# A change to a kernel

A Trainium2 kernel in raw Bass. Each change is traced through the code before it is run; then its result is given, and at the end why.

## The inputs

From the reference program:

~~~python
D_MODEL = 1024
BATCH = 1
SEQ = 512
DEPTH = 1
N_MIXERS = 3
EPS = 1e-6
ATTN_GROUPS = ((128, 1), (512, 4), (2048, 16))
ATTN_N_GROUPS = len(ATTN_GROUPS)
ATTN_HEADS_PER_GROUP = 8
ATTN_HEAD_DIM = 64
ATTN_BLOCK = 128
ATTN_GROUP_WIDTH = ATTN_HEADS_PER_GROUP * ATTN_HEAD_DIM
ATTN_IN_WIDTH = ATTN_N_GROUPS * 3 * ATTN_GROUP_WIDTH
CONV_CHANNELS = D_MODEL
CONV_WIDTH = 31
HGRN_EXPAND = 128
HGRN_HEADS = D_MODEL // HGRN_EXPAND
HGRN_KEY_DIM = HGRN_HEADS * HGRN_EXPAND
HGRN_HEAD_V = D_MODEL // HGRN_HEADS
HGRN_VALUE_DIM = HGRN_HEADS * HGRN_HEAD_V
HGRN_CHUNK = 64
FFN_HIDDEN = 2816
FFN_CONV_WIDTH = 3
N_ATTN_LAYERS = len(range(0, DEPTH, N_MIXERS))
N_CONV_LAYERS = len(range(1, DEPTH, N_MIXERS))
N_HGRN_LAYERS = len(range(2, DEPTH, N_MIXERS))
MEM_LEN = 256
BLOCK = 128
WINDOW = 128
DA_HEADS = 8
DA_HEAD_DIM = 64
DA_V_DIM = 2 * DA_HEAD_DIM
WA_HEADS = 16
WA_KV_HEADS = 4
WA_HEAD_DIM = 64
XA_HEADS = 4
XA_HEAD_DIM = 256
N_BRANCH = 3
IN_W = sum(IN_WIDTHS)
def setup_inputs(seed=0):
    out = dict(first_inputs(seed))
    for name, value in second_inputs(seed + 1).items():
        if name != "x":
            out[name + "_2"] = value
    return out
def setup_inputs(seed=0):
    import zlib
    import numpy as np
    out = dict(_drawn_inputs(seed))
    spreads = {}
    factors = {'mixer_norm': 5.975,
     'ffn_norm': 2.765,
     'attn_q_gain': 8.0,
     'attn_k_gain': 8.0,
     'mem_norm_g_2': 8.0,
     'da_lambda_q1_2': 2.908,
     'da_subln_g_2': 21.504,
     'wa_sink_2': 64.0,
     'ffn_conv_b': 5.329,
     'da_lambda_k2_2': 5.722,
     'w_wa_o_2': 5.561,
     'ffn_norm_g_2': 8.0,
     'w_router_2': 2.784,
     'w_exp_gate_2': 2.791}
    for name, (base, spread) in spreads.items():
        noise = np.random.default_rng([zlib.crc32(name.encode()), seed]).standard_normal(out[name].shape)
        drawn = base * np.exp(spread * noise) if base else spread * noise
        out[name] = __import__('jax').numpy.asarray(drawn.astype(out[name].dtype))
    for name, factor in factors.items():
        out[name] = (out[name] * factor).astype(out[name].dtype)
    return out
~~~

## The kernel

This version passes the check below. Parts that the changes do not touch are left out, as marked.

~~~python
import concourse.bass as bass
from concourse import mybir
from contextlib import ExitStack
S, D, P = 512, 1024, 128
TT, KT = S // P, D // P
EPS = 1e-6
NEG = -1e30
GROUPS, HEADS1, DH = 3, 8, 64
GW = HEADS1 * DH
FH, FB = 2816, 2816 // P
MEM = 256
DA_H, WA_H, WA_KV, XA_H, NB = 8, 16, 4, 4, 3
NE, CAP, FE = 16, 64, 2048
# ... lines 14 to 20 stand in the diff
_at = 0
for _n, _w in (("daq", 1024), ("dak", 1024), ("dav", 1024), ("waq", 1024), ("wak", 256),
               ("wav", 256), ("xaq", 1024), ("gate", 3072)):
    COL[_n] = _at
    _at += _w
MIXG, FFNG, ATTG, MEMG, FFN2G, CB, CW = 0, 8, 16, 24, 32, 40, 84
QG, KG, SUBG, NVEC = 216, 219, 222, 223
NORM_TILES = [TT, MEM // P, TT, TT, TT]
WA_KB = [[0, 1], [0, 1, 2], [1, 2, 3], [2, 3]]
WA_UNIT = [[(i, 2 * qh + i // 2, kb) for i in range(4) for kb in WA_KB[2 * qh + i // 2]] for qh in range(2)]
def da_slope(h):
    return 2.0 ** (-8.0 * (h + 1) / DA_H)
def wa_slope(h):
    return 2.0 ** (-8.0 * (h + 1) / WA_H)
def build(nc, I, out):
# ... lines 36 to 38 left out
    with ctx:
        def sb(name, shape, dt=f32):
            return ctx.enter_context(nc.sbuf_tensor(name, shape, dt))
        def sem(name):
            return ctx.enter_context(nc.semaphore(name))
        def place(t, words):
            return t, nc.sbuf_base - 4 * words
        ring, ring_at = place(sb("ring", [P, NS, SLOT]), NS * SLOT)
        x = sb("x", [P, TT, D])
        hT, hT_at = place(sb("hT", [P, KT, S]), KT * S)
        arena, arena_at = place(sb("arena", [P, ARENA]), ARENA)
        one = sb("one", [P, 1])
# ... lines 51 to 57 stand in the diff
        ssq = sb("ssq", [P, TT])
        rstd = sb("rstd", [P, TT])
        stat = sb("stat", [P, GROUPS, TT, 2, HEADS1])
        class_of = sb("class_of", [P, 4])
        sink = sb("sink", [P, WA_H])
        nsink = sb("nsink", [P, WA_H])
        lamsc = sb("lamsc", [P, 4])
        mx = sb("mx", [P, 2, 4])
        nmx = sb("nmx", [P, 2, 4])
        lsum = sb("lsum", [P, 2, 4])
        esink = sb("esink", [P, 2, 4])
        rl = sb("rl", [P, 2, 4])
        ps = ctx.enter_context(nc.psum_tensor("ps", [P, 8, 512], f32))
        nm1, l1 = stat[:, :, :, 0, :], stat[:, :, :, 1, :]
        def ar(off, *shape):
            n = 1
            for s in shape:
                n *= s
            v = arena[:, off:off + n]
            if len(shape) == 2:
                v = v.rearrange("p (a b) -> p a b", a=shape[0])
            elif len(shape) == 3:
                v = v.rearrange("p (a b c) -> p a b c", a=shape[0], b=shape[1])
            return v
        def part(name, base, off, *shape):
            return nc.alloc_sbuf_tensor_at(name, [P, *shape], f32r, offset=base + 4 * off)[:]
        w_hi = part("w_hi", ring_at, RS * SLOT, 2, HALF)
        w_lo = part("w_lo", ring_at, RS * SLOT + 2 * HALF, 2, HALF)
        h_hi = part("h_hi", hT_at, 0, KT, S)
        h_lo = part("h_lo", ring_at, RS * SLOT + 4 * HALF, KT, S)
        oT_hi = part("oT_hi", arena_at, 0, 4, S)
        oT_lo = part("oT_lo", arena_at, 2048, 4, S)
        act_hi = part("act_hi", arena_at, 0, FB, S)
        act_lo = part("act_lo", arena_at, 13312, FB, S)
        mem_hi = part("mem_hi", arena_at, 25856, KT, MEM)
        mem_lo = part("mem_lo", arena_at, 27904, KT, MEM)
        br_hi = part("br_hi", arena_at, 4096, KT, S)
# ... lines 95 to 100 stand in the diff
        mask = ar(18432, 4, 256)
        sm = ar(19456, 3, 512)
        pt1 = ar(20992, 2, 512)
        sq = ar(22016, 2, 512)
        rt = ar(23040, 4, 512)
        token_of = ar(25088, S)
        m2i = arena[:, 25600:25856].bitcast(i32)
        xn0, junk0 = ar(6144, TT, D), ar(10240, D)
        memt = ar(11264, 2, D)
        mk_new, mv_new = ar(6144, KT, MEM), ar(8192, 2, D)
        oT = ar(10240, 4, S)
# ... lines 112 to 118 stand in the diff
        vrow = ar(0, 4, P)
        xn = ar(19968, TT, D)
        junk = ar(24064, D)
        junk2 = ar(24576, D)
        cg = ar(11264, 2, S)
        cu = ar(12288, 2, S)
        da_q, da_k, da_v = ar(23040, KT, S), ar(14848, KT, S), ar(18944, TT, D)
        o_raw = o_da = da_k
        da_e = ar(4096, 3, 4, S)
        da_pt = ar(10240, 2, 4, 256)
        wdist = ar(12288, 384)
        dist = ar(30208, 896)
        dtmp = ar(14336, 896)
        lamv = ar(10240, 4, 64)
        wa_q, wa_k, wa_v = ar(0, KT, S), ar(27136, WA_KV, S), ar(29184, TT, 256)
# ... lines 134 to 140 stand in the diff
        xa_pt = ar(29184, 4, S)
        merged = ar(23040, KT, S)
        sg = ar(12288, 4, S)
        h2 = ar(0, TT, D)
        xeT = ar(8192, KT, P)
        act_e = [ar(9216, FT, CAP), ar(25600, FT, CAP)]
        Y = ar(10240, D)
        act_tok = ar(11264, FE // 2)
        sg_e = ar(12288, FE)
# ... lines 150 to 196 left out
        consts, masks_done, m2i_ready, m2_ready = sem("consts"), sem("masks_done"), sem("m2i_ready"), sem("m2_ready")
# ... lines 198 to 203 left out
        r_ps, rowd, rowexp, coef_done, bc_ps, bc_done = (sem(n) for n in ("r_ps", "rowd", "rowexp", "coef_done", "bc_ps", "bc_done"))
# ... lines 205 to 212 left out
        on_sq, on_ps, on_rt, on_rr, on_done = (sem(n) for n in ("on_sq", "on_ps", "on_rt", "on_rr", "on_done"))
# ... lines 214 to 241 left out
        def fill_ended(fill, u, part):
            job = fill[u][part] if u >= 0 else ()
# ... lines 244 to 276 left out
        for g in range(GROUPS):
# ... lines 278 to 284 left out
        by_act = list(range(stage["mem_v"] + 2, len(halves) + 2))
# ... lines 286 to 304 left out
        by_act += range(stage["f1"] + 2, stage["f2"] + 10)
# ... lines 306 to 318 left out
        for g in range(GROUPS):
            for p in range(HEADS1 // 2):
# ... lines 321 to 326 left out
        def fills(g):
            if g + 1 < GROUPS:
                todo = [("v", 2 * m + i, part) for m in range(2) for part in range(2) for i in range(2)]
# ... lines 330 to 335 left out
        FILL = [fills(g) for g in range(GROUPS)]
# ... lines 337 to 414 left out
        def _(pool):
            n = [0]
            def link(ins):
                n[0] += 1
                ins.then_inc(pool_c, 1)
                pool.wait_ge(pool_c, n[0])
            at = [0]
            def split(n):
                for i in range(at[0], n):
# ... lines 424 to 428 left out
                    by_pool = i + 1 - sum(a <= i for a in by_act)
                    w = view(ring[:, c % RS, :])
                    hi, lo = (v[:, i % 2, :].rearrange("p (k n) -> p k n", k=w.shape[1]) for v in (w_hi, w_lo))
                    if i in by_act:
                        pool.wait_ge(w_highA, by_act.index(i) + 1)
                    else:
                        nc.gpsimd.tensor_tensor(hi, w, one[:].unsqueeze(2).to_broadcast(list(w.shape)),
                                                ALU.mult).then_inc(w_high, 1)
                        pool.wait_ge(w_high, by_pool)
                    nc.gpsimd.tensor_tensor(lo, w, hi.bitcast(f32), ALU.subtract).then_inc(w_split, 1)
                at[0] = n
            nc.gpsimd.memset(one[:], 1.0)
            nc.gpsimd.memset(ident[:], 0.0)
            nc.gpsimd.memset(mean64[:], 0.0)
            nc.gpsimd.memset(epsb[:], EPS)
# ... lines 444 to 449 stand in the diff
            nc.gpsimd.affine_select(out=ident[:], in_=ident[:], compare_op=ALU.not_equal, fill=1.0, base=0,
                                    pattern=[[-1, P]], channel_multiplier=1).then_inc(consts, 1)
            nc.gpsimd.iota(m2i.rearrange("p (c k) -> p c k", c=2), pattern=[[0, 2], [-1, P]], base=P,
                           channel_multiplier=1).then_inc(m2i_ready, 1)
            split(2)
            def causal(v, nt):
                return nc.gpsimd.affine_select(out=v, in_=v, compare_op=ALU.is_ge, fill=NEG, base=0,
                                               pattern=[[0, nt], [-1, P]], channel_multiplier=1)
            m0 = mask[:, 0:2, :].rearrange("p a (s k) -> p a s k", s=2)
# ... lines 459 to 469 left out
            nc.gpsimd.tensor_tensor(dist, dist, dtmp, ALU.subtract).then_inc(al_done, 1)
# ... lines 471 to 476 left out
            link(nc.gpsimd.tensor_tensor(wdist, wdist, wtmp, ALU.subtract))
# ... lines 478 to 495 left out
            def gated(q):
                nc.gpsimd.tensor_tensor(pair_view(OHg), pair_view(OH),
                                        aff[:, :, 2 * q:2 * q + 2].unsqueeze(3).to_broadcast([P, TT, 2, CAP]),
# ... lines 499 to 505 left out
        def _(act):
            A = nc.scalar.activation
            F = ACT
            def norm(k, src, xbuf, ready=None):
                if k:
                    act.wait_ge(n_xn, nbase[k])
                for t in range(NORM_TILES[k]):
# ... lines 513 to 518 left out
                    A(ssq[:, t:t + 1], ssq[:, t:t + 1], F.Sqrt, bias=epsb[:], scale=1.0 / D).then_inc(n_rt, 1)
            def norm_hi(k, dst, gain, ntok, kbs=range(KT)):
                for kb in kbs:
# ... lines 522 to 524 left out
                    A(dst[:, kb, :], ps[:, (0 if k < 2 else 4) + kb % 4, 0:ntok], F.Copy,
                      scale=vec[:, gain + kb:gain + kb + 1]).then_inc(n_evA, 1)
            def high_part(i):
                c, view, _, _ = halves[i]
                act.wait_ge(landed[c % RS], 16 * (c // RS + 1))
                act.wait_ge(halves[i - 2][2], halves[i - 2][3])
                w = view(ring[:, c % RS, :])
                A(w_hi[:, i % 2, :].rearrange("p (k n) -> p k n", k=w.shape[1]), w, F.Copy).then_inc(w_highA, 1)
            def v_out(g, part):
                for t in (2 * part, 2 * part + 1):
                    act.wait_ge(v_ps, TT * g + t + 1)
                    A(v1[g % 2][:, t, :], ps[:, 4 + t, :], F.Copy).then_inc(v_ev, 1)
# ... lines 537 to 541 left out
            def root(n):
# ... lines 543 to 545 left out
                A(rt[:, n % 4, :], ps[:, 6 + n % 2, :], F.Sqrt, bias=epsb[:]).then_inc(rt_done, 1)
            def mk_out(j):
                act.wait_ge(mk_ps, j + 1)
                A(mk_new[:, j, :], ps[:, 4 + j % 2, 0:MEM], F.Copy).then_inc(mk_ev, 1)
            act.wait_ge(consts, 1)
# ... lines 551 to 563 left out
            for g in range(GROUPS):
                L = UB[g + 1] - UB[g]
                for i in range(L + 4):
                    for part in ended(g, i, "v"):
                        v_out(g + 1, part)
# ... lines 569 to 575 left out
                    if i < L:
# ... lines 577 to 579 left out
                        for h in (2 * p, 2 * p + 1):
                            for j, t in enumerate(tiles):
                                c = 256 * (h % 2) + w * j
                                last = A(sm[:, u % 3, c:c + w], sm[:, u % 3, c:c + w], F.Exp,
                                         bias=nm1[:, g, t, h:h + 1], accum_out=l1[:, g, t, h:h + 1])
                        last.then_inc(p_done, 1)
                    m = u - 1
                    if 1 <= i <= L:
# ... lines 588 to 590 left out
                        A(pt1[:, m % 2, :], ps[:, 2, :], F.Copy).then_inc(pt_done, 1)
                    m = u - 2
                    if 2 <= i <= L + 1 and pair_ends(m):
                        act.wait_ge(pv_done, m + 1)
                        o, i_ = U[:, g, units[m][1], :], ps[:, 3, :]
                        if g:
                            o = o.rearrange("p (j c) -> p c j", c=4)
                            i_ = i_.rearrange("p (c j) -> p c j", c=4)
                        A(o, i_, F.Copy).then_inc(o_ev, 1)
            def mv_out(half):
                for t in range(2):
# ... lines 602 to 608 stand in the diff
            for i in range(4):
                high_part(by_act[i])
            mv_out(0)
            oT_high_part(0)
            high_part(by_act[4])
            high_part(by_act[5])
            oT_high_part(1)
            high_part(by_act[6])
            oT_high_part(2)
            high_part(by_act[7])
            mv_out(1)
            oT_high_part(3)
            norm(2, x, junk, lambda t: (x1_done, TT + t + 1))
            norm_hi(2, h_hi, FFNG, S)
# ... lines 623 to 625 left out
            for j in range(FB + 1):
                if j < FB:
                    for i, buf in enumerate((cg, cu)):
# ... lines 629 to 631 left out
                        A(buf[:, j % 2, :], ps[:, 2 * (j % 2) + i, :], F.Identity,
                          bias=vec[:, CB + 22 * i + j:CB + 22 * i + j + 1],
# ... lines 634 to 641 left out
            for n in range(8):
                act.wait_ge(pj_ps, n + 1)
                A(da_q[:, n, :], ps[:, n % 4, :], F.Copy, scale=0.125 / da_slope(n)).then_inc(pjA, 1)
            for n in range(16, J_F1):
                if PJ[n] == "A":
                    act.wait_ge(pj_ps, n + 1)
                    if n < 24:
                        t, half = (n - 16) % 4, (n - 16) // 4
                        A(da_v[:, t, half * 512:half * 512 + 512], ps[:, n % 4, :], F.Copy).then_inc(pjA, 1)
                    else:
                        A(wa_v[:, n - 24, :], ps[:, n % 4, 0:256], F.Copy).then_inc(pjA, 1)
            act.wait_ge(lam_sum, 1)
            A(lamsc[:, 0:2], lamsc[:, 0:2], F.Exp).then_inc(lam_exp, 1)
            def wa_feature(j):
                act.wait_ge(pj_ps, J_F1 + j + 1)
                if j >= 2:
                    A(wa_q[:, j - 2, :], ps[:, 3, :], F.Copy, scale=wq_scale[:, j - 2:j - 1]).then_inc(pjA, 1)
                else:
                    for i in range(2):
                        for o in range(2):
                            last = A(wa_k[64 * o:64 * o + 64, 2 * j + i, :], ps[64 * i:64 * i + 64, 3, :], F.Copy)
                    last.then_inc(pjA, 1)
                high_part(stage["f1"] + j + 2)
            for u in range(19):
# ... lines 666 to 670 left out
                if u < 16:
                    act.wait_ge(dnm_done, u + 1)
                    for i in range(4):
                        last = A(da_e[:, u % 3, i, :], da_e[:, u % 3, i, :], F.Exp, bias=nmx[:, u % 2, i:i + 1],
# ... lines 675 to 679 left out
                if 2 <= u <= 17:
                    m = u - 2
                    for i in range(2):
# ... lines 683 to 685 left out
                        A(da_pt[:, m % 2, :, i * P:(i + 1) * P], ps[:, i, :].rearrange("p (k q) -> p k q", k=4),
                          F.Copy).then_inc(dpt_done, 1)
                if u >= 4 and u % 2 == 0:
                    act.wait_ge(dpv, u - 2)
                    A(o_raw[:, (u - 4) // 2, :], ps[:, 2, :], F.Copy).then_inc(dO_ev, 1)
# ... lines 691 to 694 left out
            def wa_copy(m, i):
# ... lines 696 to 700 left out
                A(wa_pt[:, b0:b0 + nb, :], ps[:, i % 2, 0:nb * P].rearrange("p (b q) -> p b q", b=nb),
                  F.Copy).then_inc(wpt_done, 1)
            def xa_query(j):
                act.wait_ge(pj_ps, J_F2 + j + 1)
                A(xa_q[:, j, :], ps[:, 3, :], F.Copy, scale=0.0625).then_inc(pjA, 1)
                high_part(stage["f2"] + j + 2)
            def da_square(h):
                if h >= 2:
                    act.wait_ge(on_ps, h - 1)
                A(osq[:, h % 2, :], o_raw[:, h, :], F.Square).then_inc(on_sq, 1)
            for u in range(18):
# ... lines 712 to 719 left out
                if u < 16:
                    act.wait_ge(wnm_done, u + 1)
                    p, qh = u // 2, u % 2
                    for i in range(4):
                        c0, c1 = (P if (qh, i // 2) == (0, 0) else 0), (256 if (qh, i // 2) == (1, 1) else 384)
                        v = wa_p[:, u % 3, i, c0:c1]
                        A(v, v, F.Exp, bias=nmx[:, u % 2, i:i + 1], accum_out=lsum[:, u % 2, i:i + 1])
                    for m in range(2):
                        last = A(esink[:, u % 2, :].rearrange("p (q m) -> p m q", m=2)[:, m, :],
                                 nmx[:, u % 2, :].rearrange("p (q m) -> p m q", m=2)[:, m, :], F.Exp,
                                 bias=sink[:, 2 * p + m:2 * p + m + 1])
                    last.then_inc(we_done, 1)
                if u >= 3 and u % 2:
                    act.wait_ge(wpv, u - 1)
                    A(o_wa[:, (u - 3) // 2, :], ps[:, 2, :], F.Copy).then_inc(wO_ev, 1)
                if 1 <= u <= 16:
                    wa_copy(u - 1, 0)
                    wa_copy(u - 1, 1)
                if 11 <= u < 15:
                    da_square(2 * (u - 11))
            def gate_raw(n):
                act.wait_ge(g_ps, n + 1)
                A(sg[:, n, :], ps[:, 7, :], F.Copy).then_inc(g_raw, 1)
            def branch_high(b, k):
# ... lines 744 to 750 stand in the diff
                if u == 4:
                    gate_raw(2)
                if u < XA_H:
                    if u >= 2:
                        act.wait_ge(xt_ps, 2 * (u - 1))
                    for qb in range(4):
                        act.wait_ge(xnm_done, 2 * u + qb // 2 + 1)
                        A(xa_p[:, u % 2, qb, :], ps[:, 4 + qb // 2, MEM * (qb % 2):MEM * (qb % 2) + MEM], F.Exp, bias=nmx[:, u % 2, qb:qb + 1],
                          accum_out=lsum[:, u % 2, qb:qb + 1]).then_inc(xe1_done, 1)
                if u:
                    h = u - 1
                    for kb in range(2):
# ... lines 763 to 765 left out
                        A(xa_pt[:, 2 * (h % 2) + kb, :], ps[:, kb, :], F.Copy).then_inc(xpt_done, 1)
# ... lines 767 to 785 left out
            A(mx[:, 0, 0:1], epsb[:], F.Sqrt)
            for half in range(2):
                if half:
                    for kb in (0, 2):
                        act.wait_ge(n_tp, 32 + kb + 1)
                        A(hT[:, kb, :], ps[:, kb, :], F.Copy).then_inc(n_evA, 1)
# ... lines 792 to 797 left out
            for kb in (4, 6):
                act.wait_ge(n_tp, 32 + kb + 1)
                A(hT[:, kb, :], ps[:, kb - 4, :], F.Copy).then_inc(n_evA, 1)
            act.wait_ge(half_done, 1)
            A(ssq[:], ssq[:], F.Sqrt, bias=epsb[:], scale=1.0 / D).then_inc(n_rt, 1)
            act.wait_ge(rt_ps, 1)
            A(parts_T, ps[:, 4, :], F.Copy).then_inc(parts_ev, 1)
            A(mx[:, 0, 0:1], epsb[:], F.Exp)
            act.wait_ge(lg_done, 1)
            A(lg, lg, F.Exp).then_inc(lexp, 1)
            for t in range(TT):
                A(h2[:, t, :], x[:, t, :], F.Copy, scale=rstd[:, t:t + 1]).then_inc(xs_done, 1)
            act.wait_ge(h2_done, TT)
            act.dma_start(fing, I["final_norm_g_2"].partition_broadcast(P)).then_inc(in_moe, 16)
            for q in range(PAIRS):
# ... lines 813 to 820 left out
                if q == PAIRS - 1:
                    A(mx[:, 0, 0:1], epsb[:], F.Sqrt)
# ... lines 823 to 825 left out
                A(ohst, ps[:, 7, :], F.Copy).then_inc(st_done, 1)
                for a in range(2):
# ... lines 828 to 830 left out
                    A(Y[64 * a:64 * a + 64, 0:512], ps[0:64, 4 + a, :], F.Copy).then_inc(yA_done, 1)
            for t in range(TT):
# ... lines 833 to 837 left out
                A(ssq[:, t:t + 1], ssq[:, t:t + 1], F.Sqrt, bias=epsb[:], scale=1.0 / D).then_inc(f_rt, 1)
        @block.vector
        def _(dve):
            V = nc.vector
            n_ = [0]
            def link(ins):
                n_[0] += 1
                ins.then_inc(dve_c, 1)
                dve.wait_ge(dve_c, n_[0])
# ... lines 847 to 850 left out
            V.tensor_scalar(mask[:, 3, :], m2i, 0.0, NEG, ALU.is_gt, ALU.mult).then_inc(m2_ready, 1)
            def norm(k, src, dst):
                for t in range(NORM_TILES[k]):
                    dve.wait_ge(n_rt, nbase[k] + t + 1)
                    link(V.reciprocal(rstd[:, t:t + 1], ssq[:, t:t + 1]))
                    V.tensor_scalar(dst[:, t, :], src[:, t, :], rstd[:, t:t + 1], None, ALU.mult).then_inc(n_xn, 1)
            def norm_lo(k, dst, high, gain, ntok, kbs=range(KT)):
                for kb in kbs:
                    dve.wait_ge(n_evA, 8 * k + kb + 1)
# ... lines 860 to 865 stand in the diff
            V.tensor_scalar(vec[:, QG:QG + 3], vec[:, QG:QG + 3], DH ** -0.5, None, ALU.mult)
            V.tensor_scalar(vec[:, SUBG:SUBG + 1], vec[:, SUBG:SUBG + 1], 0.8, None, ALU.mult).then_inc(vec_done, 1)
            dve.wait_ge(vec_done, 1)
            norm_lo(0, h_lo, h_hi, MIXG, S)
            norm(1, memt, memt)
            def raw(n):
                g, b = n // 8, n % 8
                o, a = qk[g % 2][:, b, :], ps[:, 4 + n % 2, :]
                if g:
# ... lines 875 to 884 left out
                V.reciprocal(rt[:, n % 4, :], rt[:, n % 4, :]).then_inc(rr_done, 1)
                dve.wait_ge(rr_done, n + 1)
                dve.wait_ge(qr_done, n + 1)
                V.scalar_tensor_tensor(out=o, in0=o, scalar=vec[:, gain:gain + 1], in1=r, op0=ALU.mult,
                                       op1=ALU.mult).then_inc(qk_done, 1)
            for b in range(8):
                raw(b)
                if b:
                    scaled(b - 1)
# ... lines 894 to 905 stand in the diff
                    if i < L:
                        _, p, tiles = units[u]
                        mrow = (0 if tiles[0] == 0 else 1) if g == 0 else g + 1
                        heads = slice(2 * p, 2 * p + 2)
                        dve.wait_ge(s_ps, u + 1)
                        if u >= 3:
                            dve.wait_ge(t_ps, u - 2)
                        V.tensor_tensor(sm[:, u % 3, :].rearrange("p (h k) -> p h k", h=2), ps[:, 0:2, 0:256],
                                        mask[:, mrow, :].unsqueeze(1).to_broadcast([P, 2, 256]),
# ... lines 915 to 924 left out
            dve.wait_ge(r_ps, 1)
            V.tensor_copy(nat[:, 0, :, :], stat[:, 0, :, :, :].rearrange("p t s h -> p t (s h)"))
            link(V.tensor_tensor(picked, ps[:, 0, :].rearrange("p (a c n) -> p a c n", a=8, c=4),
                                 class_of[:].unsqueeze(1).unsqueeze(3).to_broadcast([P, 8, 4, 2 * HEADS1]), ALU.mult))
            link(V.reduce_sum(nat[:, 1:3, :, :].rearrange("p g t n -> p (g t) n"), picked.rearrange("p a c n -> p a n c"), AX.X))
            link(V.tensor_tensor(least_nm, nmn[:, 0, :, :], nmn[:, 1, :, :], ALU.min))
            link(V.tensor_tensor(least_nm, least_nm, nmn[:, 2, :, :], ALU.min))
            V.tensor_tensor(coef, least_nm.unsqueeze(1).to_broadcast([P, GROUPS, TT, HEADS1]), nmn,
                            ALU.subtract).then_inc(rowd, 1)
            dve.wait_ge(rowexp, 1)
            link(V.tensor_tensor(part_l, coef, ln, ALU.mult))
            link(V.tensor_tensor(total_l, part_l[:, 0, :, :], part_l[:, 1, :, :], ALU.add))
            link(V.tensor_tensor(total_l, total_l, part_l[:, 2, :, :], ALU.add))
# ... lines 938 to 943 stand in the diff
                dve.wait_ge(bc_ps, n + 1)
                o = oT[:, b, :] if g == 0 else ctmp[:, n % 2, :]
                V.tensor_tensor(o, ps[:, n % 4, :], U[:, g, b, :], ALU.mult).then_inc(bc_done, 1)
                dve.wait_ge(bc_done, n + 1)
                if g:
                    link(V.tensor_tensor(oT[:, b, :], oT[:, b, :], ctmp[:, n % 2, :], ALU.add))
                if g == 2:
                    dve.sem_inc(oT_done, 1)
                if g == 2 and b:
                    dve.wait_ge(oT_high, b)
                    V.tensor_tensor(oT_lo[:, b - 1, :], oT[:, b - 1, :], oT_hi[:, b - 1, :].bitcast(f32),
                                    ALU.subtract).then_inc(oT_low, 1)
            dve.wait_ge(oT_high, 4)
            V.tensor_tensor(oT_lo[:, 3, :], oT[:, 3, :], oT_hi[:, 3, :].bitcast(f32), ALU.subtract).then_inc(oT_low, 1)
# ... lines 958 to 965 left out
            for j in range(FB + 1):
# ... lines 967 to 978 left out
                if j:
# ... lines 980 to 987 left out
                    V.tensor_tensor(act_lo[:, m, :], v, act_hi[:, m, :].bitcast(f32), ALU.subtract).then_inc(act_done, 1)
# ... lines 989 to 1006 left out
            link(V.tensor_tensor(lamsc[:, 2:3], lamsc[:, 1:2], lamsc[:, 0:1], ALU.subtract))
            link(V.tensor_scalar(lamsc[:, 3:4], lamsc[:, 2:3], -0.2, None, ALU.add))
            link(V.tensor_scalar(nsink[:], sink[:], -1.0, None, ALU.mult))
            link(V.tensor_tensor(wr[:, :, 0:NE], wr[:, :, 0:NE], vec[:, FFN2G:FFN2G + KT].unsqueeze(2).to_broadcast([P, KT, NE]), ALU.mult))
# ... lines 1011 to 1053 left out
            for u in range(17):
                if u < 16:
# ... lines 1056 to 1070 left out
                    V.scalar_tensor_tensor(out=nmx[:, u % 2, :].rearrange("p (q m) -> p q m", m=2),
                                           in0=mx[:, u % 2, :].rearrange("p (q m) -> p q m", m=2), scalar=-1.0,
                                           in1=nsink[:, 2 * p:2 * p + 2].unsqueeze(1).to_broadcast([P, 2, 2]),
# ... lines 1074 to 1076 left out
            def scaled_da(h):
                dve.wait_ge(on_ps, 9 + h)
                V.scalar_tensor_tensor(out=o_da[:, h, :], in0=o_raw[:, h, :], scalar=vec[:, SUBG:SUBG + 1],
                                       in1=ps[:, 6, :], op0=ALU.mult, op1=ALU.mult).then_inc(on_done, 1)
            def branch_low(b, k):
                dve.wait_ge(br_high, b * KT + k + 1)
                V.tensor_tensor(br_lo[:, k, :], (o_da, o_wa, o_xa)[b][:, k, :], br_hi[:, k, :].bitcast(f32),
                                ALU.subtract).then_inc(br_low, 1)
            dve.wait_ge(on_rt, 1)
            V.reciprocal(ort, ort).then_inc(on_rr, 1)
            for u in range(XA_H + 2):
                if u < XA_H:
                    for b in range(2):
# ... lines 1090 to 1095 stand in the diff
                    link(V.reciprocal(rl[:, h % 2, :], lsum[:, h % 2, :]))
                    for qb in range(4):
                        v = xa_p[:, h % 2, qb, :]
                        last = V.tensor_scalar(v, v, rl[:, h % 2, qb:qb + 1], None, ALU.mult)
                    last.then_inc(ax_done, 1)
                if 1 <= u <= 4:
                    scaled_da(2 * u - 2)
                if u >= 2:
                    h = u - 2
# ... lines 1105 to 1112 left out
            for n in range(NB * KT):
# ... lines 1114 to 1123 left out
                else:
                    link(V.tensor_tensor(sg[:, n % 4, :], o, sg[:, n % 4, :], ALU.mult))
                    last = V.tensor_tensor(mv_, mv_, sg[:, n % 4, :], ALU.add)
                    if b == NB - 1:
                        link(last)
                        link(V.tensor_copy(mg_hi[:, j, :], mv_))
                        last = V.tensor_tensor(mg_lo[:, j, :], mv_, mg_hi[:, j, :].bitcast(f32), ALU.subtract)
# ... lines 1131 to 1140 left out
            V.reduce_sum(pick, ident[:].rearrange("p (g e) -> p e g", g=4)[:, 0:NE, :], AX.X)
# ... lines 1142 to 1151 left out
            link(V.tensor_tensor(lg, ps[:, 5, 0:TT * NE].rearrange("p (t e) -> p t e", t=TT), rstd[:].unsqueeze(2).to_broadcast([P, TT, NE]), ALU.mult))
            link(V.tensor_reduce(small[:, 0:4], lg, AX.X, ALU.max))
            V.tensor_tensor(lg, lg, small[:, 0:4].unsqueeze(2).to_broadcast([P, TT, NE]),
                            ALU.subtract).then_inc(lg_done, 1)
# ... lines 1156 to 1158 left out
            V.tensor_tensor(aff, lg, small[:, 8:12].unsqueeze(2).to_broadcast([P, TT, NE]),
# ... lines 1160 to 1171 left out
            least = ps[:, 4, 0:NE].unsqueeze(1).to_broadcast([P, TT, NE])
# ... lines 1173 to 1178 left out
            def one_hot(q):
                if q:
                    dve.wait_ge(ohg_done, q)
                V.tensor_tensor(pair_view(OH), iota1.unsqueeze(1).unsqueeze(1).to_broadcast([P, TT, 2, CAP]),
                                slotT[:, :, 2 * q:2 * q + 2].unsqueeze(3).to_broadcast([P, TT, 2, CAP]),
# ... lines 1184 to 1247 left out
        def _(pe):
# ... lines 1249 to 1284 left out
            def norm_into(o, k, src, ntile, h):
                ntok = ntile * P
                for t in range(ntile):
                    pe.wait_ge(n_xn, nbase[k] + t + 1)
                    for kb in range(4):
                        last = nc.tensor.transpose(ps[:, 4 + kb, t * P:(t + 1) * P], src[:, t, kb * P:(kb + 1) * P], ident[:])
# ... lines 1291 to 1293 left out
                for kb in range(4, KT + 4):
                    pe.wait_ge(n_evD, 8 * k + kb - 3)
                    if kb < KT:
                        for t in range(ntile):
                            last = nc.tensor.transpose(ps[:, 4 + kb % 4, t * P:(t + 1) * P], src[:, t, kb * P:(kb + 1) * P], ident[:])
# ... lines 1299 to 1305 left out
            pe.wait_ge(consts, 1)
            v_w, qk_w, mk_w = {}, {}, {}
            def v_part(g, half, part):
                if part == 0:
                    v_w[half] = take(2)
                w = v_w[half]
                for t in (2 * part, 2 * part + 1):
                    if half == 0 and g:
                        if part == 0:
# ... lines 1315 to 1326 left out
                if half < 3 and part == 1:
# ... lines 1328 to 1367 left out
            def mv_part(half, i):
                w = take(2)
                for t in range(2):
                    o = ps[:, 4 + 2 * half + t, :]
                    if i == 0:
                        if half:
                            pe.wait_ge(rt_done, 23 + t)
                        else:
                            pe.wait_ge(mk_ev, 7 + t)
                    for k in range(2):
                        kb = 2 * i + k
                        mm(o, tile_of(mem_hi, kb, t), w[0][:, k, :], start=(kb == 0), stop=False)
                        mm(o, tile_of(mem_hi, kb, t), w[1][:, k, :], start=False, stop=False)
                        last = mm(o, tile_of(mem_lo, kb, t), w[0][:, k, :], start=False, stop=(kb == KT - 1))
                    if i == 3:
                        last.then_inc(mk_ps, 1)
                if i < 3:
                    last.then_inc(w_used, 1)
            def fill(g, f):
# ... lines 1387 to 1389 left out
                elif kind == "qk":
# ... lines 1391 to 1393 left out
            def norm_T(k, src, ntile, kb):
                for t in range(ntile):
                    last = nc.tensor.transpose(ps[:, kb % 4, t * P:(t + 1) * P], src[:, t, kb * P:(kb + 1) * P], ident[:])
                last.then_inc(n_tp, 1)
            for t in range(TT):
                pe.wait_ge(n_xn, t + 1)
                for kb in range(4):
                    last = nc.tensor.transpose(ps[:, kb, t * P:(t + 1) * P], xn0[:, t, kb * P:(kb + 1) * P], ident[:])
# ... lines 1402 to 1404 left out
            for i, (c0, n) in enumerate(((0, 84), (84, 88), (172, 44), (216, 7))):
                last = nc.tensor.transpose(ps[:, 7, c0:c0 + n], vrow[0:n, i, :], ident[0:n, 0:n])
# ... lines 1407 to 1424 left out
            for g in range(GROUPS):
# ... lines 1426 to 1436 left out
                for i in range(L + 2):
                    u, todo = UB[g] + i, FILL[g][i + 1]
                    if i < L:
# ... lines 1440 to 1442 left out
                        for j, t in enumerate(tiles):
                            for s_ in range(2) if (g, t) == (0, 0) else (0,):
                                for h in range(2):
# ... lines 1446 to 1448 left out
                                    elif t:
# ... lines 1450 to 1458 left out
                    if 1 <= i <= L:
# ... lines 1460 to 1462 left out
                        for j in range(4):
                            last = nc.tensor.transpose(ps[:, 2, j * P:(j + 1) * P], sm[:, m % 3, j * P:(j + 1) * P], ident[:])
# ... lines 1465 to 1478 left out
                                    kb = t if g else t - 1 + s_
                                    c = 256 * h + P * s_
                                    last = mm(ps[64 * h:64 * h + 64, 3, t * P:(t + 1) * P],
                                              Vt[:, kb, (2 * p + h) * DH:(2 * p + h + 1) * DH], pt1[:, m % 2, c:c + P],
                                              start=(g > 0 or s_ == 0 or t == 0), stop=(g > 0 or s_ == 1))
                        last.then_inc(pv_done, 1)
                    for f in todo[2:]:
                        fill(g, f)
            def coefs(b):
# ... lines 1488 to 1499 stand in the diff
            for g in (1, 2):
                for t in range(TT):
                    c = 256 * (g - 1) + 64 * t
                    last = mm(ps[:, 0, c:c + 64], token_of[:, t * P:(t + 1) * P],
                              stat[:, g, :, :, :], start=True, stop=True)
            last.then_inc(r_ps, 1)
            for i in range(3):
                mv_part(0, i)
# ... lines 1508 to 1515 stand in the diff
            coefs(2)
            mv_part(1, 2)
            coefs(3)
            mv_part(1, 3)
            def out_proj(h, nk, sem_ps):
                for half in range(2):
                    to_tokens([ps[:, 4 * half + t, :] for t in range(TT)], tile_of, h, nk, sem_ps, None, last_oT)
            def last_oT(i):
                pe.wait_ge(oT_low, 4)
# ... lines 1525 to 1584 left out
            for u in range(19):
# ... lines 1586 to 1592 left out
                if 2 <= u <= 17:
                    m = u - 2
                    pe.wait_ge(a_done, m + 1)
                    for i in range(2):
                        if m:
                            pe.wait_ge(dpt_done, 2 * (m - 1) + i + 1)
                        for kb in range(4):
                            last = nc.tensor.transpose(ps[:, i, kb * P:(kb + 1) * P], da_e[:, m % 3, 2 * i, kb * P:(kb + 1) * P], ident[:])
# ... lines 1601 to 1630 left out
            for u in range(18):
# ... lines 1632 to 1642 left out
                def wa_T(m, i):
                    for j, (b, qb, kb) in enumerate(WA_UNIT[m % 2][4 * i:4 * i + 4]):
                        c = (kb - qb + 1) * P
                        last = nc.tensor.transpose(ps[:, i % 2, j * P:(j + 1) * P], wa_p[:, m % 3, b, c:c + P], ident[:])
                    last.then_inc(wt_ps, 1)
                if u >= 2:
                    pe.wait_ge(wpt_done, 3 * (u - 2) + 1)
                    wa_T(u - 2, 2)
                if FILL2[u][0]:
                    proj_part(J_F2 + FILL2[u][0][0], FILL2[u][0][1])
                if u == 16:
                    gate_part(0, range(0, 4))
                if u == 17:
                    gate_part(0, range(4, KT))
# ... lines 1657 to 1663 stand in the diff
                    m = u - 2
                    p = m // 2
                    pe.wait_ge(wpt_done, 3 * m + 3)
                    if m % 2 == 0:
                        if p:
                            pe.wait_ge(wO_ev, p)
                        else:
                            pe.wait_ge(dO_ev, 8)
                    blocks = WA_UNIT[m % 2]
# ... lines 1673 to 1687 left out
                    if m:
                        pe.wait_ge(wpt_done, 3 * m)
                    else:
                        pe.wait_ge(dpt_done, 32)
                    wa_T(m, 0)
                    wa_T(m, 1)
            pe.wait_ge(wO_ev, WA_H // 2)
            pe.wait_ge(wpt_done, 48)
            pj_all_done(pe, J_M)
# ... lines 1697 to 1706 stand in the diff
                        if u and qb % 2 == 0:
                            pe.wait_ge(xe1_done, 4 * (u - 1) + qb + 2)
                        o = ps[:, 4 + qb // 2, MEM * (qb % 2):MEM * (qb % 2) + MEM]
                        for db in range(2):
                            last = mm(o, xa_q[:, 2 * u + db, qb * P:(qb + 1) * P], mkT[:, 2 * u + db, :],
                                      start=(db == 0), stop=(db == 1))
                        if qb % 2:
                            last.then_inc(sx_ps, 1)
                if u == 0:
# ... lines 1716 to 1720 left out
                if u >= 2:
                    h = u - 2
                    pe.wait_ge(xpt_done, 2 * h + 2)
                    if h == 0:
                        pe.wait_ge(on_rt, 1)
# ... lines 1726 to 1732 left out
                if 1 <= u <= XA_H:
                    h = u - 1
                    pe.wait_ge(ax_done, h + 1)
                    for kb in range(2):
                        if h:
                            pe.wait_ge(xpt_done, 2 * (h - 1) + kb + 1)
                        for qb in range(4):
                            last = nc.tensor.transpose(ps[:, kb, qb * P:(qb + 1) * P], xa_p[:, h % 2, qb, kb * P:(kb + 1) * P], ident[:])
                        last.then_inc(xt_ps, 1)
                    root_of(2 * u - 1)
            for m in range(NB * KT // 4):
                for i, h in enumerate(((h_hi, h_lo), (br_hi, br_lo))):
                    for n in range(4 * m, 4 * m + 4):
# ... lines 1746 to 1749 left out
                        elif n == 1:
                            pe.wait_ge(xO_ev, 8)
                        elif n == 3:
# ... lines 1753 to 1760 left out
            def x_T(kb):
                for t in range(TT):
                    last = nc.tensor.transpose(ps[:, kb, t * P:(t + 1) * P], x[:, t, kb * P:(kb + 1) * P], ident[:])
# ... lines 1764 to 1770 left out
            def second_half_T(t):
# ... lines 1772 to 1774 left out
                for kb in range(4, KT):
                    last = nc.tensor.transpose(ps[:, kb - 4, t * P:(t + 1) * P], x[:, t, kb * P:(kb + 1) * P], ident[:])
# ... lines 1777 to 1794 left out
            for t in range(TT):
                last = nc.tensor.transpose(ps[0:NE, 5, t * P:(t + 1) * P], aff[:, t, :], ident[:])
            last.then_inc(affT_ps, 1)
            pe.wait_ge(least_d, 1)
            nc.tensor.transpose(ps[:, 4, 0:NE], top[:, CAP - 1:CAP].to_broadcast([NE, P]),
                                ident[0:NE, 0:NE]).then_inc(least_ps, 1)
# ... lines 1801 to 1803 left out
            for t in range(TT - 1):
                mm(cum[:, :, t + 1:TT, :], ones, ge[:, :, t:t + 1, :].to_broadcast([P, 2, TT - 1 - t, NE]), start=False, stop=False)
            for t in range(TT):
                last = mm(cum[:, 1, :, :], ones, ge[:, 0, t:t + 1, :].to_broadcast([P, TT, NE]), start=False, stop=(t == TT - 1))
            last.then_inc(cum_ps, 1)
            pe.wait_ge(h2_done, TT)
            def expert_w(n):
                q, i = n // 48, n % 48
                c, part = (2 * (i // 4) + i % 2, i // 2 % 2) if i < 32 else (16 + (i - 32) // 2, i % 2)
                m = ECH * q + c
                if m == NEC - 1 and part:
# ... lines 1815 to 1817 left out
                return chunk_place(m)[:, part * SLOT:(part + 1) * SLOT]
# ... lines 1819 to 1831 left out
            def gates_in(q):
# ... lines 1833 to 1837 left out
                for t in range(TT):
                    last = nc.tensor.transpose(ps[:, 7, t * P:(t + 1) * P], OHg[:, t, :], ident[:])
# ... lines 1840 to 1868 left out
            def act_T(e):
# ... lines 1870 to 1874 left out
                for i in range(2):
                    for j in range(4):
                        f = 4 * i + j
                        last = nc.tensor.transpose(ps[:, act_bank(e, i), j * P:(j + 1) * P], act_tok[:, 4 * P * (f // 4) + f % 4:4 * P * (f // 4 + 1):4], ident[:])
# ... lines 1879 to 1927 left out
~~~

## The check

Each version is built for the chip and then run in the instruction-level simulator with its race detector on. The run must end, and the outputs must be finite and agree with the reference within bounds. A version can fail by a data race, a semaphore race, a deadlock, NaN or inf, wrong values, a read of memory that it has not written, or a refusal by the build. The simulator fills memory that was never written with NaN and refuses most reads of bytes that still belong to an earlier tile. The race detector takes semaphore waits and drains, with what follows from them, as order. Queue order serves between TensorE's matmuls and transposes, except in the row-tile case below; on another engine it does not order a compute instruction's write after an earlier compute instruction's read, whatever the distance. It also counts as data races, when nothing orders them, two engines on one PSUM bank and 32-partition quadrant, reads included; two matmuls from different row tiles of one tiling mode into one bank and quadrant; and two Pool instructions in which different Q7 cores both read or both write the same 16 partitions, the cores being counted from each operand's start partition. A wait on an engine's compute instruction covers its earlier compute instructions. Most reads of SBUF or PSUM bytes last written under another tensor's name are refused, padding included.

## Change 1, to the kernel above

~~~diff
--- before.py
+++ after.py
@@ -14,7 +14,7 @@
 PAIRS, FT = NE // 2, FE // P
 NS, SLOT = 8, 2048
 ES = 9
-ARENA = 31360
+ARENA = 31232
 RS = 4
 HALF = SLOT // 2
 COL = {}
@@ -51,7 +51,8 @@
         wq_scale = sb("wq_scale", [P, WA_H // 2])
         ident = sb("ident", [P, P])
         mean64 = sb("mean64", [P, P])
-        head_col = sb("head_col", [P, 15])
+        head_col = sb("head_col", [P, 47])
+        sel = sb("sel", [P, DA_H], f32r)
         vec = sb("vec", [P, NVEC])
         wr = sb("wr", [P, KT, 32])
         epsb = sb("epsb", [P, 1])
@@ -95,6 +96,9 @@
         br_lo = part("br_lo", arena_at, 8192, KT, S)
         mg_hi = part("mg_hi", arena_at, 0, KT, S)
         mg_lo = part("mg_lo", arena_at, 27136, KT, S)
+        coef_pair = part("coef_pair", arena_at, 23040, S)
+        sel_wide = part("sel_wide", arena_at, 23552, GROUPS * HEADS1, 64)
+        root_pair = part("root_pair", arena_at, 11264, S)
         qk = [ar(0, 8, S), ar(6144, 8, S)]
         v1 = [ar(4096, TT, GW), ar(10240, TT, GW)]
         U = ar(12288, GROUPS, 4, S)
@@ -112,7 +116,8 @@
         picked = ar(20992, 8, 4, 2 * HEADS1)
         nat = ar(21504, GROUPS, TT, 2 * HEADS1)
         nmn, ln = nat[:, :, :, 0:HEADS1], nat[:, :, :, HEADS1:2 * HEADS1]
-        coef = ar(21696, GROUPS, TT, HEADS1)
+        coef_t = ar(21696, TT, GROUPS * HEADS1)
+        coef = coef_t.rearrange("p t (g h) -> p g t h", g=GROUPS)
         part_l = ar(21792, GROUPS, TT, HEADS1)
         least_nm, total_l = ar(21888, TT, HEADS1), ar(21920, TT, HEADS1)
         ctmp = ar(22016, 2, 512)
@@ -134,7 +139,7 @@
         o_wa = wa_q
         wa_p = ar(4096, 3, 4, 384)
         wa_pt = ar(8704, 20, P)
-        osq, ort = ar(11264, 2, S), ar(14336, S)[0:DA_H]
+        osq, ort = ar(11264, 2, S), ar(14336, S)[0:40]
         xa_q, mkT, mv = ar(18944, KT, S), ar(23040, KT, MEM), ar(25088, 2, D)
         o_xa = xa_q
         xa_p = ar(27136, 2, 4, MEM)
@@ -444,6 +449,7 @@
             nc.gpsimd.memset(wr[:, :, NE:32], 0.0)
             link(nc.gpsimd.memset(head_col[:], 0.0))
             nc.gpsimd.memset(head_col[:, 7:8], 1.0 / 128)
+            nc.gpsimd.memset(head_col[:, 39:40], 1.0 / 128)
             link(nc.gpsimd.memset(mask[:], 0.0))
             nc.gpsimd.memset(mean64[0:64, 0:64], 1.0 / 64)
             link(nc.gpsimd.memset(mean64[64:128, 64:128], 1.0 / 64))
@@ -602,7 +608,9 @@
                     act.wait_ge(mk_ps, 8 + 2 * half + t + 1)
                     A(mv_new[:, t, half * 512:half * 512 + 512], ps[:, 4 + 2 * half + t, :], F.Copy).then_inc(mk_ev, 1)
             act.wait_ge(rowd, 1)
-            A(coef, coef, F.Exp).then_inc(rowexp, 1)
+            A(coef_t, coef_t, F.Exp).then_inc(rowexp, 1)
+            act.wait_ge(r_ps, 2)
+            A(coef_pair[0:24, :], ps[0:24, 3, :], F.Copy).then_inc(rowexp, 1)
             def oT_high_part(b):
                 act.wait_ge(oT_done, b + 1)
                 A(oT_hi[:, b, :], oT[:, b, :], F.Copy).then_inc(oT_high, 1)
@@ -744,7 +752,9 @@
                 A(br_hi[:, k, :], (o_da, o_wa, o_xa)[b][:, k, :], F.Copy).then_inc(br_high, 1)
             gate_raw(0)
             act.wait_ge(on_ps, 8)
-            A(ort, ps[0:DA_H, 3, :], F.Sqrt, bias=epsb[0:DA_H]).then_inc(on_rt, 1)
+            A(ort, ps[0:40, 3, :], F.Sqrt, bias=epsb[0:40]).then_inc(on_rt, 1)
+            act.wait_ge(on_rr, 1)
+            A(root_pair[0:40, :], ort, F.Copy).then_inc(on_rt, 1)
             for u in range(XA_H + 1):
                 if u == 1:
                     gate_raw(1)
@@ -860,6 +870,10 @@
                     V.scalar_tensor_tensor(out=dst[:, kb, :], in0=ps[:, (0 if k < 2 else 4) + kb % 4, 0:ntok],
                                            scalar=vec[:, gain + kb:gain + kb + 1], in1=high[:, kb, :].bitcast(f32),
                                            op0=ALU.mult, op1=ALU.subtract).then_inc(n_evD, 1)
+            link(V.memset(sel[:].bitcast(f32), 0.0))
+            dve.wait_ge(consts, 1)
+            for r in (0, 32):
+                V.tensor_copy(sel[r:r + DA_H, :], ident[r:r + DA_H, r:r + DA_H])
             norm(0, x, xn0)
             dve.wait_ge(vec_ps, 1)
             link(V.tensor_copy(vec[:], ps[:, 7, 0:NVEC]))
@@ -894,12 +908,22 @@
                 if b in (3, 5, 6):
                     norm_lo(1, mem_lo, mem_hi, MEMG, MEM, {3: range(4), 5: (4, 5), 6: (6, 7)}[b])
             scaled(7)
+            def coef_tables(i):
+                if i == 0:
+                    V.memset(coef_pair[0:64, :].bitcast(f32), 0.0)
+                elif i == 1:
+                    link(V.memset(sel_wide[0:64].bitcast(f32), 0.0))
+                else:
+                    r = 32 * (i - 2)
+                    V.tensor_copy(sel_wide[r:r + 24], ident[r:r + 24, r:r + 24].unsqueeze(2).to_broadcast([24, 24, 64]))
             dve.wait_ge(masks_done, 1)
             V.tensor_copy(token_of.rearrange("p (j c) -> p j c", c=4), ident[:].unsqueeze(2).to_broadcast([P, P, 4]))
             V.reduce_sum(class_of[:], ident[:].rearrange("p (j c) -> p c j", c=4), AX.X)
             for g in range(GROUPS):
                 L = UB[g + 1] - UB[g]
                 for i in range(L + 4):
+                    if g == 2 and i < 4:
+                        coef_tables(i)
                     for n in ended(g, i, "qk"):
                         raw(n)
                     u = UB[g] + i
@@ -938,6 +962,9 @@
             link(V.reciprocal(total_l, total_l))
             V.tensor_tensor(coef, coef, total_l.unsqueeze(1).to_broadcast([P, GROUPS, TT, HEADS1]),
                             ALU.mult).then_inc(coef_done, 1)
+            dve.wait_ge(rowexp, 2)
+            V.tensor_tensor(coef_pair[32:56, :], ps[0:24, 3, :], coef_pair[0:24, :].bitcast(f32),
+                            ALU.subtract).then_inc(coef_done, 1)
             dve.wait_ge(o_ev, 4 * GROUPS)
             for n in range(12):
                 b, g = n // 3, n % 3
@@ -1090,6 +1117,10 @@
                         dve.wait_ge(sx_ps, 2 * u + b + 1)
                         V.tensor_reduce(nmx[:, u % 2, 2 * b:2 * b + 2], ps[:, 4 + b, :].rearrange("p (q k) -> p q k", q=2),
                                         AX.X, ALU.max, negate=True).then_inc(xnm_done, 1)
+                if u == 0:
+                    dve.wait_ge(on_rt, 2)
+                    V.tensor_tensor(root_pair[32:40, :], ort[32:40], root_pair[32:40, :].bitcast(f32),
+                                    ALU.subtract).then_inc(on_rr, 1)
                 if 1 <= u <= XA_H:
                     h = u - 1
                     dve.wait_ge(xe1_done, 4 * h + 4)
@@ -1488,12 +1519,9 @@
                 for n in range(3 * b, 3 * b + 3):
                     if n >= 4:
                         pe.wait_ge(bc_done, n - 3)
-                    for t in range(TT):
-                        for h in range(2):
-                            last = mm(ps[64 * h:64 * h + 64, n % 4, t * P:(t + 1) * P],
-                                      coef[:, n % 3, t, 2 * b + h:2 * b + h + 1].to_broadcast([P, 64]), ident[:],
-                                      start=True, stop=True)
-                    last.then_inc(bc_ps, 1)
+                    c = HEADS1 * (n % 3) + 2 * b
+                    mm(ps[:, n % 4, :], sel_wide[0:56, c:c + 2, :].rearrange("p h d -> p (h d)"), coef_pair[0:56, :],
+                       start=True, stop=True).then_inc(bc_ps, 1)
             pe.wait_ge(sm_done, UB[3])
             pe.wait_ge(nm_done, UB[3])
             pe.wait_ge(p_done, UB[3])
@@ -1508,8 +1536,12 @@
             pe.wait_ge(coef_done, 1)
             pe.wait_ge(pt_done, UB[3])
             pe.wait_ge(o_ev, 4 * GROUPS)
+            for t in range(TT):
+                last = nc.tensor.transpose(ps[0:24, 3, t * P:(t + 1) * P], coef_t[:, t, :], ident[:])
+            last.then_inc(r_ps, 1)
+            mv_part(0, 3)
+            pe.wait_ge(coef_done, 2)
             coefs(0)
-            mv_part(0, 3)
             coefs(1)
             mv_part(1, 0)
             mv_part(1, 1)
@@ -1657,7 +1689,7 @@
                 def da_sum(h):
                     pe.wait_ge(pjA, PJ[:J_M].count("A"))
                     pe.wait_ge(on_sq, h + 1)
-                    mm(ps[0:DA_H, 3, :], head_col[:, 7 - h:15 - h], osq[:, h % 2, :], start=(h == 0), stop=(h == 7)).then_inc(on_ps, 1)
+                    mm(ps[0:40, 3, :], head_col[:, 7 - h:47 - h], osq[:, h % 2, :], start=(h == 0), stop=(h == 7)).then_inc(on_ps, 1)
                 if 12 <= u < 16:
                     da_sum(2 * (u - 12))
                 if u >= 2:
@@ -1697,10 +1729,10 @@
             pe.wait_ge(sw_done, 64)
             pe.wait_ge(in_mem, 80)
             def root_of(h):
-                pe.wait_ge(on_rr, 1)
+                pe.wait_ge(on_rr, 2)
                 if h:
                     pe.wait_ge(on_done, h)
-                mm(ps[:, 6, :], ident[0:DA_H, h:h + 1].to_broadcast([DA_H, P]), ort, start=True, stop=True).then_inc(on_ps, 1)
+                mm(ps[:, 6, :], sel[0:40, h:h + 1].to_broadcast([40, P]), root_pair[0:40, :], start=True, stop=True).then_inc(on_ps, 1)
             for u in range(XA_H + 2):
                 if u < XA_H:
                     for qb in range(4):
~~~

### Trace

**Step 1. The diff in order.**
- ARENA goes from 31360 to 31232 words.
- `head_col` widens from 15 to 47 columns, and `sel` [P, 8] f32r is new.
- New views `coef_pair` (arena 23040, 512 words), `sel_wide` (23552, 24×64 words) and `root_pair` (11264, 512 words).
- `coef` becomes a view of `coef_t` [P, 4, 24].
- `ort` grows to 40 rows.
- Pool: one more memset, column 39 of `head_col`.
- ACT: after `rowd`, a new wait `r_ps` ≥ 2 and a copy from bank 3 into `coef_pair`, `rowexp` reaching 2. Later `ort` has 40 rows, and `root_pair` is written with `on_rt` reaching 2.
- DVE: builds `sel`; `coef_tables(0..3)` in group 2; two subtractions with `coef_done` and `on_rr` reaching 2.
- PE: `coefs` becomes one matmul per n; four transposes into bank 3 with `r_ps` reaching 2; `mv_part(0, 3)` moves before `coefs(0)`; `da_sum` has 40 columns; `root_of` uses `sel` and `root_pair`.

**Step 2. Space and bounds.** Does a view overrun 31232? `mg_lo` ends at 27136 + 4096 = 31232, `xa_pt` at 29184 + 2048 = 31232, `dist` at 31104. All fit. Per partition 512 bytes go away, while 128 bytes (`head_col`) and 32 bytes (`sel`) are added, so the total falls.

**Step 3. `sel` and `head_col`.** The linked `V.memset(sel[:].bitcast(f32), 0.0)` is followed by `dve.wait_ge(consts, 1)`, which covers `ident`. Copies at r = 0 and 32 start both operands in one quadrant. For h = 0 `da_sum` reads columns 7..46, whose 1/128 entries are columns 7 and 39, giving rows 0 and 32. For h = 7 it reads columns 0..39, giving rows 7 and 39. Rows 8..31 hold zero sums, so the root is sqrt(EPS) and its reciprocal is finite; `sel` has zeros there. The values are right.

**Step 4. Table contents.** `coef_pair[0:64]` and `sel_wide[0:64]` are cleared under their own names. ACT then writes rows 0:24, DVE rows 32:56, and the matmul reads rows 0:56, so no byte is unwritten. Column c = 8·(n % 3) + 2b: n = 0 gives 0, n = 5 (b = 1, g = 2) gives 18, n = 11 (b = 3, g = 2) gives 22. Each picks `(g h)` rows c and c + 1 for output rows 0:64 and 64:128, as the old loops did. The subtraction has one PSUM input and one SBUF input, which is within the limit the Trainium skill gives for VectorE on PSUM.

**Step 5. Old owners of 23040..25088.** `rt` lies there. Does a DVE memset overwrite a slot still being read? `rt[:, 0, :]` is `coef_pair`; its last group-2 reader is `scaled(20)`, and `scaled(21)` waits on `rr_done` afterwards, which covers it. For slots 1 to 3 the memset comes at i = 1, after `dve.wait_ge(s_ps, u + 1)` of i = 0. What PE waits for there, lines 1426 to 1436, is left out, so whether `scaled(23)` is covered is not shown. It stays open.

**Step 6. Bank 3.** The transposes follow `pe.wait_ge(o_ev, 4 * GROUPS)`, so the earlier ACT reads are over. ACT reads after `r_ps` 2, DVE after `rowexp` 2, and n = 3 rewrites the bank only after `pe.wait_ge(coef_done, 2)`. No two engines meet there.

**Step 7. Can ACT's new wait be met?** ACT now runs, in queue order: `Exp` (`rowexp` 1), `act.wait_ge(r_ps, 2)`, the copy, and only then `for i in range(4): high_part(by_act[i])`. PE runs: `last.then_inc(r_ps, 1)`, then `for i in range(3): mv_part(0, i)`, then the waits, then the transposes that raise `r_ps` to 2. So `mv_part(0, 0..2)` must all be issued before ACT can reach any `high_part`. Which weight halves do they need?

`by_act = list(range(stage["mem_v"] + 2, len(halves) + 2))`. Each `mv_part` takes one weight piece of 2 × 512 = 1024 words, which is HALF, and there are 2 × 4 = 8 of them. ACT calls `by_act[0]` to `by_act[7]` in this section, eight as well. So the stage spans eight halves, M to M + 7 with M = `stage["mem_v"]`, and `by_act[0]` = M + 2. The same convention shows later, where `high_part(stage["f1"] + j + 2)` follows projection j.

Therefore:
- `mv_part(0, 0)` uses half M, split by Pool alone.
- `mv_part(0, 1)` uses M + 1, split by Pool alone.
- `mv_part(0, 2)` uses M + 2 = `by_act[0]`, whose high part ACT writes.

**Step 8. The cycle by values.** For i = M + 2 Pool executes `pool.wait_ge(w_highA, by_act.index(i) + 1)`, that is `w_highA` ≥ 1, before the low part that increments `w_split`. No ACT instruction before `high_part(by_act[0])` in the printed stream raises `w_highA`. That call stands behind `r_ps` ≥ 2. The only second increment of `r_ps` is on the last bank-3 transpose, behind `mv_part(0, 2)` on PE. `mv_part(0, 2)` begins with `w = take(2)`, whose body is left out, but it must hold until both parts of M + 2 exist, since PE reads `w[0]` and `w[1]`.

ACT waits for PE, PE for Pool, Pool for ACT. Before the change ACT waited only for `rowd` there, which DVE gives after `r_ps` 1, so `high_part(by_act[0])` could run ahead of `mv_part(0, 2)`. The stop does not depend on timing: `r_ps` stays at 1, `w_highA` at 0.

Does the other half of the chain help? `coef_done` 1 comes from DVE after `rowexp` 1, which is met, but PE does not reach that wait.

**Step 9. Remaining places.** `root_pair` (11264..11776) coincides with `osq[:, 0, :]`, whose PE reads ended at `on_ps` 8, and with `br_lo[:, 6, :]` (8192 + 6·512 = 11264). `branch_low(0, 6)` could write there while `root_of(7)` still reads; its place in the DVE loop is left out, so this is only possible. It comes far later than the stop.

**Step 10. Weighing.** The cycle of steps 7 and 8 is met in the attention epilogue on every schedule, before the possible overlap of step 9; the open ordering of step 5 is earlier but not shown to fail. The forecast is a hang with ACT at `r_ps` ≥ 2, Pool at `w_highA` ≥ 1 and PE in `mv_part(0, 2)`. The residual doubt is the left-out body of `take` and the stage table.

Verdict before the run: it deadlocks (chance of passing: 6 in 100).

### Result

The version deadlocked.

~~~text
DeadlockException: Deadlock detected!
simulate(): machine quiescent with 32 timeline(s) still parked — deadlock:
  core 0 I-140: parked on SemWait { wait: SyncWait { sync_type: semaphore, id: 123, ant_name: Some("w_split"), wait_mode: sem_ge_imm, wait_value: Some(48), wait_reg: None }, receive_overhead_ns: 0 }
  core 0 I-2267: parked on SemWait { wait: SyncWait { sync_type: semaphore, id: 161, ant_name: Some("r_ps"), wait_mode: sem_ge_imm, wait_value: Some(2), wait_reg: None }, receive_overhead_ns: 8 }
  core 0 I-3993: parked on SemWait { wait: SyncWait { sync_type: semaphore, id: 163, ant_name: Some("rowexp"), wait_mode: sem_ge_imm, wait_value: Some(2), wait_reg: None }, receive_overhead_ns: 7 }
  core 0 I-7772: parked on SemWait { wait: SyncWait { sync_type: semaphore, id: 123, ant_name: Some("w_split"), wait_mode: sem_ge_imm, wait_value: Some(47), wait_reg: None }, receive_overhead_ns: 29 }
[cut]
~~~

## Trying a fix

Steps 7 and 8 found this cycle. The message parks `r_ps` ≥ 2 (ACT, before its high parts) and `rowexp` ≥ 2 (DVE); `w_split` ≥ 47 is likely `take` in `mv_part(0, 2)`, and Pool's line is cut. ACT must issue `high_part(by_act[0])` before that wait.

~~~diff
--- before.py
+++ after.py
@@ -610,10 +610,12 @@
             act.wait_ge(rowd, 1)
             A(coef_t, coef_t, F.Exp).then_inc(rowexp, 1)
-            act.wait_ge(r_ps, 2)
-            A(coef_pair[0:24, :], ps[0:24, 3, :], F.Copy).then_inc(rowexp, 1)
             def oT_high_part(b):
                 act.wait_ge(oT_done, b + 1)
                 A(oT_hi[:, b, :], oT[:, b, :], F.Copy).then_inc(oT_high, 1)
-            for i in range(4):
+            for i in range(2):
+                high_part(by_act[i])
+            act.wait_ge(r_ps, 2)
+            A(coef_pair[0:24, :], ps[0:24, 3, :], F.Copy).then_inc(rowexp, 1)
+            for i in range(2, 4):
                 high_part(by_act[i])
             mv_out(0)
~~~

The first two high parts need only the halves of `mv_part(0, 0)` and `mv_part(0, 1)` to be used, so `mv_part(0, 2)`, the transposes and `mv_part(0, 3)` can run. `high_part(by_act[2])` stands behind the copy, but PE needs it only in `mv_part(1, 0)`. Semaphore totals and space are unchanged. The `rt` reads of step 5 and the overlap of `root_pair` with `br_lo` in step 9 rest on left-out lines and remain the main risk. Chance of passing: 72 in 100.

The patched version passed the check.

The run confirms that the cycle is gone and that nothing it hid fails the check; the patched version was not run on a chip. This cures the fault, and the whole change stays. The cycle needs only `high_part(by_act[0])` ahead of the wait: `mv_part(0, 3)` comes after the transposes on PE. The copy now follows two high parts, and could also follow `high_part(by_act[3])`. That `take` holds `w_split` 47 remains a guess at left-out lines.

## Why change 1 failed

The rule comes from the code: each stream runs its waits in order, so a wait holds back everything queued behind it, including work that the awaited increment itself needs. A chip would hang too, since the same semaphore values never arrive.

The trace in hindsight. The forecast was right, and steps 7 and 8 decided it. Step 8 rested on the left-out body of `take`, and step 7 on the left-out stage table; the parked waits agree with both if half M + 2 has index 46.

Steps 5 and 9 left open the overwriting of `rt` slots 1 to 3 and the write of `br_lo[:, 6, :]` over `root_pair` against the read in `root_of(7)`. The patched version keeps these lines and met no race in the checker, which settles both there but says nothing about the chip.

To carry over. When a wait is inserted ahead of existing work on one engine, follow the increment it needs back through the other engines, and check that none of them first needs work queued behind the new wait.
